# A change to a kernel

A Trainium2 kernel in raw Bass. Each change is traced through the code before it is run; then its result is given, and at the end why.

## The inputs

From the reference program:

~~~python
D_MODEL = 2048
BATCH = 1
SEQ = 256
DEPTH = 2
CHUNK = 64
MIX_A = D_MODEL
MIX_B = D_MODEL
MIX = MIX_A + MIX_B
H_A = 8
DV_A = MIX_A // H_A
DK_A = DV_A // 2
QK_A = H_A * DK_A
H_B = 8
DB = MIX_B // H_B
CONV_W = 4
LRU_C = 8.0
EPS = 1e-6
SEG_SIZES = [2 * QK_A, MIX_A, MIX_A, MIX_A, H_A, H_A, MIX_B, MIX_B]
SPLIT_AT = [int(s) for s in np.cumsum(SEG_SIZES)[:-1]]
N_IN = int(sum(SEG_SIZES))
DEPTH_2 = 4
N_MIXERS = 3
HEAD_DIM = 128
MIX_WIDTH = (3 * D_MODEL) // 4
MIX_HEADS = MIX_WIDTH // HEAD_DIM
MEM_WIDTH = D_MODEL // 4
MEM_HEADS = MEM_WIDTH // HEAD_DIM
BRANCH_WIDTH = MIX_WIDTH + MEM_WIDTH
N_MEM = 256
GMLP_GROUP = 128
Q_BLOCK = 128
DIFF_HEAD_DIM = HEAD_DIM // 2
REL_BUCKETS = 32
REL_MAX_DIST = 128
NEG = -1e30
A_IN = 2 * MIX_WIDTH + MEM_WIDTH + BRANCH_WIDTH
B_IN = 3 * MIX_WIDTH + MIX_HEADS + MEM_WIDTH + BRANCH_WIDTH
C_IN = 3 * MIX_WIDTH + MEM_WIDTH + BRANCH_WIDTH
N_A = (DEPTH_2 + 2) // 3
N_B = (DEPTH_2 + 1) // 3
N_C = DEPTH_2 // 3
def setup_inputs(seed=0):
    out = dict(first_inputs(seed))
    for name, value in second_inputs(seed + 1).items():
        if name != "x":
            out[name + "_2"] = value
    return out
def setup_inputs(seed=0):
    import zlib
    import numpy as np
    out = dict(_drawn_inputs(seed))
    spreads = {}
    factors = {'i_bias': 8.0,
     'head_norm_g': 4.263,
     'b_a': 8.0,
     'b_x': 8.0,
     'mem_norm_g_2': 8.0,
     'mem_q_norm_g_2': 8.0,
     'mem_k_norm_g_2': 8.0,
     'a_ln_g_2': 5.253,
     'a_ln_b_2': 8.0,
     'b_q_norm_g_2': 8.0,
     'b_k_norm_g_2': 8.0,
     'c_q_norm_g_2': 8.0,
     'c_k_norm_g_2': 7.994,
     'c_subln_g_2': 8.0}
    for name, (base, spread) in spreads.items():
        noise = np.random.default_rng([zlib.crc32(name.encode()), seed]).standard_normal(out[name].shape)
        drawn = base * np.exp(spread * noise) if base else spread * noise
        out[name] = __import__('jax').numpy.asarray(drawn.astype(out[name].dtype))
    for name, factor in factors.items():
        out[name] = (out[name] * factor).astype(out[name].dtype)
    return out
~~~

## The kernel

This version passes the check below. Parts that the changes do not touch are left out, as marked.

~~~python
from contextlib import ExitStack
import concourse.bass as bass
import numpy as np
from concourse import mybir
F32 = mybir.dt.float32
F32R = mybir.dt.float32r
U16 = mybir.dt.uint16
ALU = mybir.AluOpType
ACT = mybir.ActivationFunctionType
AX = mybir.AxisListType
P = 128
D = 2048
S = 256
KT = D // P
CH = 512
NB = 8
KB = KT // NB
RING = 4
LEAD = 3
FIRST = 2
MEM_AT = (0, 3, 5, 7)
TBC = 16
EPS = 1e-6
HA = 8
DV = 256
COL_QK, COL_V, COL_O, COL_ZA = 0, 2048, 4096, 6144
COL_G = 8192
COL_XB = 8208
COL_ZB = 10256
MIXW = 1536
MH = 12
NG, HG, QC, LB, LW, BA, BX, LM = 0, 16, 32, 96, 112, 176, 192, 208
NPAR = 224
NG2, FGN, MQ, MK_, BQ, BK, CQ, CK, CS = 0, 64, 80, 84, 88, 89, 90, 91, 92
NPAR2 = 93
C_ID, C_TRI, C_CAUSAL, C_BLK, C_BMUL, C_ONE = 0, 128, 384, 768, 1152, 1280
N_CONST = C_ONE + 1
def bucket_onehot():
    oh = np.zeros((32, 384), np.float32)
    first = BUCKET_FIRST
    for r in range(383):
        rel = r - 255
        n = abs(rel)
        b = n if n < 8 else 8 + sum(n >= f for f in first)
        oh[(16 if rel > 0 else 0) + b, r] = 1.0
    return oh
BUCKET_FIRST = (12, 16, 23, 32, 46, 64, 91)
# ... lines 48 to 60 left out
class Piece:
    def __init__(self, kind, *, l=0, j=0, h=0, hh=0, m=0, p=0, i=0, a=0, r=0, w=0, grp=0,
                 src=None, dst=None, ready=None, kt0=0, gain=None, rs=None, sub=0, store=None, hn=None,
                 taps=0, bias=0, g=None, two=False, cols=0, weights=None, xt=None, chunk=None, mode=None,
                 bank=None, gives=None, at=None, pt=None, ms=None, to=None, form=None, par=0, emptied=None,
                 order=None, times=None, twin=None, buf=None):
        self.kind = kind
        self.l, self.j, self.h, self.hh, self.m, self.p = l, j, h, hh, m, p
        self.i, self.a, self.r, self.w, self.grp = i, a, r, w, grp
        self.src, self.ready, self.dst, self.kt0, self.gain, self.store = src, ready, dst, kt0, gain, store
        self.rs, self.sub, self.taps, self.bias, self.to = rs, sub, taps, bias, to
        self.two, self.cols, self.weights = two, cols, weights
        self.hn, self.g, self.xt, self.chunk, self.at, self.pt, self.ms = hn, g, xt, chunk, at, pt, ms
        self.mode, self.bank, self.gives = mode, bank, gives
        self.times, self.twin, self.buf = times, twin, buf
        self.form, self.par, self.emptied, self.order = form, par, emptied, order
BANKS = {
    "tp": {"tr": "tp_lo", "t1": "tp_lo"}, "qt": {"tr": "qt_out", "t1": "qt_out"}, "rx": {"nm": "rx_out"},
    "gates_mm": {"nm": "gr_in"}, "gates_col": {"tr": "gc_out"},
    "ms": {"sc": "ms_p"}, "mo": {"nm": "mo_out", "sc": "mo_out"},
    "lgate": {"tr": "lw_out"}, "pt": {"tr": "pt_out"}, "pv": {"nm": "pv_out"}, "pvt": {"t1": "pv_out"}, "lm": {"sc": "lm_exp"},
    "sv": {"sc": "sv_out", "nm": "sv_out"}, "params": {"tr": "par_out"}, "tbias": {"nm": "tb_out"},
    "wst": {"tr": "ws_out", "t1": "ws_out"}, "ct": {"tr": "ct_out"}, "cz": {"tr": "lrz_y"},
}
EMPTIED = {"hn": "hn_out", "vt": "vt_out", "cq": "cq_x", "cx": "cx_x", "mv": "mv_out", "to": "to_out",
           "gt": "gt_out", "zb": "zb_out", "ge": "ge_x", "ox": "ox_out"}
ISSUE, JOIN, LOW = 7, 5, 2
TIMES = {"jn_hi": 2, "jn_lo": 2, "tp_pe": 2, "tp_hi": 2, "tp_lo": 2, "ge_o": 2, "ge_x": 2, "ge_y": 2, "ge_t": 2}
class Plan:
    def __init__(self):
        self.slots = []
        self.at = {}
        self.chunks = 0
        self.blocks = 0
        self.emptier = [None, None]
    def here(self):
        return len(self.slots)
    def piece(self, slot, kind, **kw):
        p = Piece(kind, **kw)
        self.at.setdefault(slot, []).append(p)
        return p
    def empty(self, n):
        self.slots += [None] * n
    def chunk(self, weights, form, src, kind, need=None, order=None, **kw):
        par = self.chunks % 2
        c = Piece("chunk", weights=weights, form=form, src=src, par=par, emptied=self.emptier[par],
                  order=order or range(NB))
        self.chunks += 1
        for i in range(NB):
            self.slots.append((c, i, self.blocks, (need or {}).get(i)))
            self.blocks += 1
        c.done = self.blocks
        e = self.piece(self.here(), kind, chunk=c, **kw)
        self.emptier[par] = (EMPTIED[kind], e)
        return e
    def pair(self, a, b, ends, need=None):
        cs = []
        for weights, form, src, kind, kw in (a, b):
            par = self.chunks % 2
            cs.append(Piece("chunk", weights=weights, form=form, src=src, par=par, emptied=self.emptier[par],
                            order=kw.pop("order", None) or range(NB)))
            self.chunks += 1
        out, start = [], 0
        for end in ends:
            for c, (_, _, _, kind, kw) in zip(cs, (a, b)):
                for i in range(start, end):
                    self.slots.append((c, i, self.blocks, (need or {}).get(i) if c is cs[0] else None))
                    self.blocks += 1
                if end == NB:
                    c.done = self.blocks
                    e = self.piece(self.here(), kind, chunk=c, **kw)
                    self.emptier[c.par] = (EMPTIED[kind], e)
                    out.append((e, self.here()))
            start = end
        return out
    def close(self):
        self.empty(max(self.at) + 1 - self.here())
        count, last, holder, used = {}, {}, {}, {}
        for s in range(self.here()):
# ... lines 140 to 143 left out
            for p in here:
                p.n = count.get(p.kind, 0)
                count[p.kind] = p.n + 1
                p.last = dict(last)
                p.used = dict(used)
                p.prev = {}
                kind = "pvt" if p.kind == "pv" and p.mode == "C" else p.kind
# ... lines 151 to 160 left out
def make_plan():
    pl = Plan()
    def tp(slot, src, ready, dst, kt0, gain):
        return pl.piece(slot, "tp", src=src, ready=ready, dst=dst, kt0=kt0, gain=gain)
    def apart(slot, src, ready, buf):
        q = pl.piece(slot, "apart", src=src, ready=ready, buf=buf)
        pl.piece(slot + ISSUE, "turn", at=q, buf=buf)
        return q
    def xbar(slot, src, ready, dst, kt0, gain, buf, join=JOIN):
        q = apart(slot, src, ready, buf)
        p = pl.piece(slot + join, "join", dst=dst, kt0=kt0, gain=gain, at=q, buf=buf)
        pl.piece(slot + join + LOW, "low", at=p, buf=buf)
        return p
    def tiles(pieces, signal="tp_lo", where=(0, 2, 4, 6)):
        if signal == "tp_lo":
            return {i + h: ("jn_lo" if p.kind == "join" else signal, p, h) for i, p in zip(where, pieces)
                    for h in range(2)}
        return {i: (signal, p) for i, p in zip(where, pieces)}
    def gate_rows(slot, two):
        pl.piece(slot, "gates_row", two=two)
        for r in range(2):
            pl.piece(slot + 2 + 2 * r, "gates_ser", two=two, r=r)
        pl.piece(slot + 6, "gates_sum", two=two)
        if two:
            pl.piece(slot + 8, "gates_exp")
# ... lines 186 to 193 left out
    for j in range(4):
        mem_tp.append(tp(FIRST + (-1, 2, 6, 9)[j], "x%d" % j, ("x_in%d" % j, 16), "y", 4 * j,
                         ("mg", 4 * j, 1)))
        pl.piece(FIRST + 4 * j - (1 if j else -1), "sq", j=j, ready=("x_in%d" % j, 16))
# ... lines 198 to 200 left out
    for i in range(4):
        keys = (("w_mem_kv_2", i, 0, 0), "tok", "y", "hn", dict(rs="m", sub=4))
        values = (("w_mem_kv_2", i, 512, 0), "tok", "y", "vt", dict(rs="m", store=("mv", i)))
        if i == 0:
            _, (hn, _) = pl.pair(values, keys, (2, 4, 6, 8), need=tiles(mem_tp))
        else:
            hn = pl.chunk(*keys[:4], **keys[4])
        pl.piece(pl.here() + 3, "qt", hn=hn, gain=("par2", MK_ + i), dst="kt", store=("mk", i))
        if i:
            pl.chunk(*values[:4], **values[4])
        pl.piece(pl.here() - (1 if i == 0 else 6), "sq", j=i, ready=("tokens_in%d" % i, 16))
        xt.append(tp(pl.here() - (1 if i == 0 else 4), "x%d" % i, ("tokens_in%d" % i, 16), "u", 4 * i,
                     ("par", NG + 4 * i, 1)))
    for l in range(2):
        base = pl.here()
        pl.piece(base + 1, "rs", dst="x")
        pl.piece(base + 5, "rxd")
        pl.piece(base + 6, "rx")
        for j in range(4):
            cq = pl.chunk(("w_in", l, COL_QK + CH * j, 0), "tok", "u", "cq", need=tiles(xt) if j == 0 else None)
            pl.piece(pl.here() + 1, "ct", to="cq", at=cq)
            for r in range(2):
                pl.piece(pl.here() + 2 + r, "conv", to="cq", r=r, l=l, taps=QC + 4 * j)
            pl.piece(pl.here() + 4, "cqs", j=j)
        pl.piece(base + 33, "gates_w", cols=16, weights=("w_in", l, COL_G))
        g = pl.piece(base + 36, "gates_mm", xt=xt[3])
        pl.piece(base + 39, "gates_in", g=g, l=l, two=True)
        gate_rows(base + 40, True)
        pl.piece(base + 47, "spread", l=l)
        pl.piece(base + 51, "gates_col", g=g, two=True)
        ya, lr = [], []
        for p in range(4):
            pl.chunk(("w_in", l, COL_V + CH * p, 0), "tok", "u", "mv")
            pl.chunk(("w_in", l, COL_O + CH * p, 0), "tok", "u", "to")
            pl.chunk(("w_in", l, COL_ZA + CH * p, 0), "tok", "u", "gt")
            s = pl.here()
            for hh in range(2):
                ms = pl.piece(s + 1 + 2 * hh, "ms", l=l, h=2 * p + hh)
                pl.piece(s + 2 + 2 * hh, "mo", ms=ms, l=l, h=2 * p + hh, hh=hh)
            mf = pl.piece(s + 5, "mf", l=l, p=p)
            gain = ("par", l * NPAR + HG + 4 * p, 1)
            ya.append(tp(s + 8, "o", ("mf_out", mf), "y", 12, gain) if p == 3 else
                      xbar(s + 8, "o", ("mf_out", mf), "y", 4 * p, gain, "m"))
        def lru_in(p):
            cx = pl.chunk(("w_in", l, COL_XB + CH * p, 0), "tok", "u", "cx")
            pl.piece(pl.here() + 1, "ct", to="cx", at=cx)
            for r in range(2):
                pl.piece(pl.here() + 2 + r, "conv", to="cx", r=r, l=l, taps=LW + 4 * p, bias=LB + 4 * p)
            c = pl.here() + 1
            c += 4 if p == 0 else 2
            for w in range(2):
                pl.piece(pl.here() + 4 + w if p == 0 else pl.here() - 2 + 2 * w, "wax", w=w)
            pl.piece(c + 1, "cvs")
            for w in range(2):
                pl.piece(c + 3 + w, "lgate", l=l, p=p, w=w)
            pl.piece(c + 5, "lru", l=l, p=p)
            pl.piece(c + 6, "lrq", l=l, p=p)
            pl.piece(c + 6, "lri", l=l, p=p)
            pl.piece(c + 7, "lra", l=l, p=p)
            pl.piece(c + 8, "lrt", l=l, p=p)
            pl.piece(c + 9, "lrs", l=l, p=p)
        def lru_gate(p):
            zb = pl.chunk(("w_in", l, COL_ZB + CH * p, 0), "tok", "u", "zb")
            pl.piece(pl.here() + 3, "cz", at=zb)
            pl.piece(pl.here() + 5, "lrz", l=l, p=p)
            lr.append(pl.piece(pl.here() + 7, "lry", l=l, p=p))
        pl.piece(pl.here() + 5, "load_wax", l=l, p=0)
        lru_in(0)
        for j in range(4):
            pl.chunk(("w_out", l, CH * j, 0), "tok", "y", "ox", j=j, store=False,
                     need=tiles(ya) if j == 0 else None)
        for p in range(4):
            if p:
                pl.piece(pl.here(), "load_wax", l=l, p=p)
                lru_in(p)
            lru_gate(p)
        h0 = pl.here()
        xt = []
        oxs = pl.pair(*((("w_out", l, CH * j, D), "tok", "y", "ox", dict(j=j, store=False)) for j in range(2)),
                      (6, 8), need=tiles(lr, "yb_lo"))
        for j in range(4):
            if j >= 2:
                ox = pl.chunk(("w_out", l, CH * j, D), "tok", "y", "ox", j=j, store=False)
                oxs.append((ox, pl.here()))
            ox, o = oxs[j]
            pl.piece(o, "sq", j=j, ready=("ox_out", ox))
            gain = ("par2", FGN + 4 * j, 1) if l else ("par", NPAR + NG + 4 * j, 1)
            xt.append(tp(o + 1, "x3", ("ox_out", ox), "u", 12, gain) if j == 3 else
                      xbar(o + 1, "x%d" % j, ("ox_out", ox), "u", 4 * j, gain, "u%d" % (j % 2)))
    pl.piece(h0 + 12, "load_fg")
    pl.piece(pl.here() + 1, "rs", dst="f")
    for j in range(4):
        fn = pl.piece(pl.here() + 2 + j, "fnorm", j=j)
        pl.piece(pl.here() + 3 + j, "sq", j=j, ready=("fn_out", fn))
    for i in range(4):
        kind = "ABCA"[i]
        w_in = {"A": ("a_w_in_2", i // 3), "B": ("b_w_in_2", 0), "C": ("c_w_in_2", 0)}[kind]
        col_mq = {"A": 2 * MIXW, "B": 3 * MIXW + MH, "C": 3 * MIXW}[kind]
        col_g = col_mq + 512
        base = pl.here()
        pl.piece(base + 1, "load_kv", i=i)
        need = tiles(xt)
        def gate(grp):
            pl.chunk(w_in + (col_g + CH * grp, 0), "tok", "u", "gt")
        def queries(col, sub, gain, dst, need=None):
            hn = pl.chunk(w_in + (col, 0), "tok", "u", "hn", need=need, rs="x", sub=sub)
            pl.piece(pl.here() + 3, "qt", hn=hn, gain=gain, dst=dst, store=None)
        def attention(mode, grp, slot):
            late = mode == "C"
            heads = []
            for step in range(6):
# ... lines 312 to 318 left out
                if step < 4:
                    h = 4 * grp + step
                    if late:
                        pl.piece(s - 2, "cb", h=h)
                    at = [pl.piece(s, "lm" if mode == "mem" else "lg", mode=mode, j=step, h=h, m=m,
                                   bank="nm" if m else "sc", i=i, gives="lg_l") for m in range(2 if late else 1)]
                    at[0].twin = at[-1]
                    for m, a in enumerate(at):
                        pl.piece(s + 1 + m, "ex", mode=mode, m=m, at=[a])
                    heads.append([at, pl.piece(s + 2, "pr", mode=mode, j=step, at=at), None])
            if late:
                pl.piece(s, "fc")
            fi = pl.piece(s + 2, "fi")
            gain = ("par2", CS, 0) if late else None
            return (tp(s + 4, "o", ("fi_out", fi), "y", 8, gain) if grp == 2 else
                    xbar(s + 3, "o", ("fi_out", fi), "y", 4 * grp, gain, "a" if kind == "A" else "b",
                         4 if grp == 3 else JOIN))
        if kind == "A":
            pl.piece(base + 3, "wst_in", a=i // 3)
            pl.piece(base + 20, "wst", a=i // 3, r=0)
            pl.piece(base + 21, "wst", a=i // 3, r=1)
            for j in range(3):
                pl.chunk(w_in + (MIXW + CH * j, 0), "tok", "u", "ge", to=("vg", j), need=need)
                pl.piece(pl.here() + 1, "lst", a=i // 3, j=j)
                need = None
            pl.piece(base + 3 + 4 * (i == 0), "rs", dst="x", times="f" if i == 0 else None)
            for j in range(3):
                pl.piece(pl.here() + 2 + 2 * j, "ln", a=i // 3, j=j)
            queries(col_mq, 4, ("par2", MQ + i, "mem"), "qt")
            gate(3)
            tm = attention("mem", 3, pl.here() - NB + 4)
            ts = []
            for grp in range(3):
                pl.chunk(w_in + (CH * grp, 0), "tok", "u", "ge", to=("ug", grp))
                gate(grp)
                sv = pl.piece(pl.here() + 1, "sv", grp=grp)
                ts.append(tp(pl.here() + 4, "o", ("sv_out", sv), "y", 8, None) if grp == 2 else
                          xbar(pl.here() + 4, "o", ("sv_out", sv), "y", 4 * grp, None, "a" if grp else "a0"))
        else:
            queries(col_mq, 4, ("par2", MQ + i, "mem"), "qt", need=need)
            pl.piece(base + 3, "rs", dst="x")
            gate(3)
            tm = attention("mem", 3, pl.here() - NB + 4)
            if kind == "B":
                pl.piece(base + 6, "rxd")
                pl.piece(base + 7, "rx")
                pl.piece(base + 6, "gates_w", cols=MH, weights=("b_w_in_2", 0, 3 * MIXW))
                g = pl.piece(base + 9, "gates_mm", xt=xt[3])
                pl.piece(base + 12, "gates_in", g=g, l=2, two=False)
                gate_rows(base + 13, False)
                pl.piece(base + 21, "gates_col", g=g, two=False)
                pl.piece(base + 21, "spread", l=2)
            ts = []
            sub, gq, gk = (4, BQ, BK) if kind == "B" else (8, CQ, CK)
            for grp in range(3):
                queries(CH * grp, sub, ("par2", gq, kind), "qt")
                queries(MIXW + CH * grp, sub, ("par2", gk), "kt")
                pl.chunk(w_in + (2 * MIXW + CH * grp, 0), "tok", "u", "vt", rs="x", store=None)
                h = pl.here()
                gate(grp)
                if kind == "B" and grp:
                    pl.piece(h - 4, "spread_in", grp=grp)
                ts.append(attention(kind, grp, h - 3 if kind == "B" else h - 4))
        need = tiles([ts[0], ts[1], tm, ts[2]])
        order = [0, 1, 2, 3, 6, 7, 4, 5]
        xt = []
        oxs = pl.pair(*((("w_out_2", i, CH * j, 0), "tok", "y", "ox", dict(j=j, store=i == 3, order=order))
                        for j in range(2)), (6, 8), need=need)
        for j in range(4):
            if j >= 2:
                ox = pl.chunk(("w_out_2", i, CH * j, 0), "tok", "y", "ox", j=j, store=i == 3)
                oxs.append((ox, pl.here()))
            ox, o = oxs[j]
            if i < 3:
                pl.piece(o, "sq", j=j, ready=("ox_out", ox))
                gain = ("par2", NG2 + 16 * (i + 1) + 4 * j, 1)
                xt.append(tp(o + 1, "x3", ("ox_out", ox), "u", 12, gain) if j == 3 else
                          xbar(o + 1, "x%d" % j, ("ox_out", ox), "u", 4 * j, gain, "u%d" % (j % 2)))
    return pl.close()
def log1p_poly(x, s, s2, acc, step, parts=(0, 1, 2)):
# ... lines 399 to 413 left out
def program(nc, A, out):
    pl = make_plan()
    V, SC_E, T, G = nc.vector, nc.scalar, nc.tensor, nc.gpsimd
    with ExitStack() as ctx:
        def sb(name, shape, dt=F32):
            return ctx.enter_context(nc.sbuf_tensor(name, shape, dt))
        def bank(name, n):
            return ctx.enter_context(nc.psum_tensor(name, [P, n, 512], F32))
        sems = {}
        def sem(name):
            if name not in sems:
                sems[name] = ctx.enter_context(nc.semaphore(name))
            return sems[name]
        RAW = sb("weights_raw", [P, RING, KB, CH])
        WH = sb("weights_hi", [P, RING, KB, CH], F32R)
        WL = sb("weights_lo", [P, RING, KB, CH], F32R)
        ACTS = {"u": (sb("u_hi", [P, KT, S], F32R), sb("u_lo", [P, KT, S], F32R)),
                "y": (sb("y_hi", [P, KT, S], F32R), sb("y_lo", [P, KT, S], F32R))}
        X = sb("x_rows", [P, 2, D])
        CST = sb("constants_sb", [P, N_CONST])
        PAR = sb("params_one", [P, 2 * NPAR])
        PAR2 = sb("params_two", [P, NPAR2])
        PARQ = sb("query_gains", [P, NPAR2])
        SM = sb("smalls", [P, 256])
        with nc.sbuf_tensor("qk_rounded", [P, 4096], F32R) as QKR:
            with nc.sbuf_tensor("work_rounded", [P, 13824], F32R) as WR:
                pass
        QKB = sb("qk_tiles", [P, 4096])
        W = sb("work", [P, 13824])
        ACC = bank("acc", 4)
        TR = bank("tr", 2)
        SCB = bank("sc", 1)
        NMB = bank("nm", 1)
        rwd = nc.dram_tensor("row_scratch", [3, MH, S], F32).ap()
        kvd = nc.dram_tensor("kv_scratch", [4, 2, P, 1024], F32).ap()
        tbd = nc.dram_tensor("bias_scratch", [MH, TBC, 384], F32).ap()
        def view(t, at, *dims):
            n = int(np.prod(dims))
            v = t[:, at:at + n]
            if len(dims) == 2:
                v = v.rearrange("p (a b) -> p a b", b=dims[1])
            if len(dims) == 3:
                v = v.rearrange("p (a b c) -> p a b c", b=dims[1], c=dims[2])
            return v
        ID = CST[:, C_ID:C_ID + P]
        ONE = CST[:, C_ONE:C_ONE + 1].to_broadcast([P, P])
        TZ = view(W, 0, 2, 512)
        XT = view(W, 0, 2, 512)
        SZ = view(W, 1024, 2, 512)
        O = view(W, 2048, 2, 512)
        JK = view(W, 3072, 512)
        VB4 = view(W, 3584, 2, 2, 257)
        TO = view(W, 4612, 2, 512)
        E = view(W, 5636, 384)
        PTM = view(W, 6020, 384)
        XP = view(W, 6404, 4, 259)
        CV = view(W, 7440, 4, 256)
        TRB = view(W, 9488, 4, 256)
        TIB = view(W, 10512, 4, 256)
        SQB = view(W, 11536, 4, 256)
        ZT = view(W, 12560, 4, 256)
        ROWS_L = view(W, 10512, 7, 256)
        RSP_L = view(W, 8464, HA, 256)
        WGR_L = view(W, 8464, KT, 16)
        QT = view(W, 3584, 4, 256)
        KTB = view(W, 4608, 4, 256)
        VB = view(W, 5632, 2, 512)
        WGR_B = view(W, 5632, KT, 16)
        WGH = ACTS["y"][0][:, 0:8].rearrange("p k (a b) -> p (k a) b", b=P)
        WGL = WGH[:, :, 64:P]
        SQ = view(W, 6656, 2, 512)
        NBUF = view(W, 7680, 2, 512)
        LBM = [view(W, 8704, 384), view(W, 12560, 384)]
        PB = [view(W, 9216, 512), view(W, 9728, 512)]
        PTB = view(W, 10240, 512)
        BT = [view(W, 10752, 256), view(W, 11008, 256)]
        BM = [view(W, 11264, 384), view(W, 11776, 384)]
        ROWS_B = view(W, 11776, 7, 256)
        RSP_B = view(W, 10752, 4, 256)
        TBV = view(W, 12560, 384)
        TBL = view(W, 12160, MH)
        OH = view(W, 12944, 384)
        LNG = view(W, 3584, MIXW)
        LNB = view(W, 5120, MIXW)
        UG = view(W, 4608, 2, 512)
        WS = view(W, 7680, MH, P)
        GX = [view(W, 9728, 512), TZ[:, 0]]
        GT = [view(W, 3072, 512), TZ[:, 1]]
        VG = view(W, 10752, 2, MIXW)
        WAX = view(QKB, 2048, 2, 4, 256)
        WXH, WXL = view(QKR, 0, 2, 4, 256), view(QKR, 2048, 2, 4, 256)
        CVH, CVL = view(WR, 12560, 4, 256), view(WR, 8464, 4, 256)
        FG = view(QKB, 0, D)
        MK = view(QKB, 2048, 4, 256)
        MV = view(QKB, 3072, 2, 512)
        WT = view(QKB, 0, MH, P)
        BSR = view(QKB, 1536, P)
        BST = view(QKB, 1664, MH)
        DG = view(W, 5636, 2, P)
        DG_B = view(W, 9216, 2, P)
        RB = sb("rms_rows", [P, S])
        MGT = sb("mem_gains", [P, 16])
        MGR = view(W, 640, P)
        DECAY = sb("lru_decay", [P, 2, 16])
        APART = {"u0": (W, 8464, 9488), "u1": (W, 10512, 11536), "q": (W, 4612, 12560), "m": (W, 10512, 11536),
                 "a": (W, 6656, 7680), "a0": (W, 8704, 5632), "b": (QKB, 0, 1024)}
        def halves(buf):
            t, a, _ = APART[buf]
            return t[:, a:a + 1024].bitcast(U16)
        def turned(buf):
            t, _, b = APART[buf]
            return t[:, b:b + 1024].bitcast(U16).rearrange("p (b k) -> p b k", k=P)
        def joined(buf):
            t, a, _ = APART[buf]
            return view(t, a, 4, S)
        at = [0]
        def small(n):
            at[0] += n
            return SM[:, at[0] - n:at[0]]
        SSQ = small(8)
        MS = small(2)
        RSTD = {"x": small(2), "m": small(2), "f": small(2)}
        HALF = {"x": small(2), "m": small(2), "f": small(2)}
        SS = small(16)
        PWH = small(16)
        TW = small(16)
        DEN = small(4)
        R4 = small(4)
        R2 = small(4)
        ST_FLAT = small(36)
        ST = ST_FLAT[:, 0:24].rearrange("p (a b) -> p a b", b=6)
        MVS = small(8).rearrange("p (a b) -> p a b", b=2)
        VV = small(4)
        PW4 = small(4)
        SC4 = small(4)
        GC = small(32)
        NMX = small(4)
        SMX = small(4)
        RRS = [small(4), small(4)]
        NLAM = small(1)
        LAMS = small(2)
        MH_ = small(16)
        GB = small(6)
        def wait(eng, name, p):
            if isinstance(p, Piece):
                p = (p.n + 1) * TIMES.get(name, 1)
            if p:
                eng.wait_ge(sem(name), p)
        def ref(eng, r):
            if r is not None and len(r) == 3:
                half(eng, r[0], r[1], r[2])
            elif r is not None:
                wait(eng, r[0], r[1])
        def half(eng, name, p, h):
            eng.wait_ge(sem(name), 2 * p.n + h + 1)
        block = ctx.enter_context(nc.Block())
        def gate_cols(w, raw, cols):
            if cols == MH:
                return w[:, :, 0:MH], raw[:, :, 0:MH]
            return (w[:, :, 0:64].rearrange("p k (g c) -> p k g c", c=32)[:, :, :, 0:HA],
                    raw.rearrange("p k (g c) -> p k g c", c=HA))
        def w_rows(weights, row0, rows, cols):
            name, l, col = weights
            return A[name][l][row0:row0 + rows, col:col + cols]
        def done(p):
            return p.chunk.done
        def param(gain, k):
            if gain[0] == "mg":
                return MGT[:, gain[1] + k:gain[1] + k + 1]
            if gain[0] == "par":
                return PAR[:, gain[1] + k:gain[1] + k + 1]
            c = gain[1] + (k if gain[2] == 1 else 0)
            return PAR2[:, c:c + 1]
        def acc(p):
            return ACC[:, 2 * p.chunk.par:2 * p.chunk.par + 2, :]
        @block.sync
        def _(sp):
# ... lines 591 to 618 left out
        def _(pool):
            G.memset(MH_, -0.5).then_inc(sem("pool_const"), 1)
            pool.wait_ge(sem("x_in1"), 16)
            PR = view(W, 0, 5, P)
# ... lines 623 to 647 left out
            LAMB = view(W, 1024, 256)
# ... lines 649 to 655 left out
            def bias_in(h):
                for a in range(P // TBC):
                    pool.dma_start(BT[h % 2][TBC * a:TBC * a + TBC],
                                   bass.AP(tensor=tbd.tensor, offset=h * TBC * 384 + P - 1 - TBC * a,
                                           ap=[[383, TBC], [1, 256]])).then_inc(sem("bt_in%d" % (h % 2)), 16)
            def spread_in(l, h, dst, heads):
                pool.dma_start(dst, bass.AP(tensor=rwd.tensor, offset=(l * MH + h) * S, ap=[[0, P], [S, heads], [1, S]])
                               ).then_inc(sem("rw_in"), 16)
            def power(src, dst, ready, p, gives, extra=None):
                wait(pool, ready, p)
                G.tensor_tensor(dst, src, MH_[:, 0:src.shape[1]], ALU.pow).then_inc(sem(gives), 1)
            for n in range(pl.here()):
                for p in pl.at[n]:
# ... lines 669 to 671 left out
                    elif k == "hn":
                        power(SS[:, 0:2 * p.sub], PWH[:, 0:2 * p.sub], "hn_ss", p, "hn_pw")
                    elif k == "mf":
                        power(VV, PW4, "mf_v", p, "mf_pw")
                    elif k == "lst" and p.j == 2:
# ... lines 677 to 695 left out
                    elif k == "load_x":
                        wait(pool, "tp_pe", p.last["tp"])
                        wait(pool, "sq_out", p.last["sq"])
                        cs = slice(CH * p.j, CH * p.j + CH)
# ... lines 700 to 716 left out
                    elif k == "spread_in":
                        wait(pool, "lg_l", p.last["lg"])
                        spread_in(2, 4 * p.grp, RSP_B, 4)
                    elif k == "load_wax":
                        wait(pool, "ms_pe", p.last["ms"])
# ... lines 722 to 737 left out
                    elif k == "wst_in":
                        wait(pool, "ox_out", p.last.get("ox"))
                        wait(pool, "jn_lo", p.last.get("low"))
                        pool.dma_start(WS, A["a_w_s_2"][p.a].rearrange("h t s -> t h s")).then_inc(sem("ws_in"), 16)
                        wait(pool, "fn_out", 4)
# ... lines 743 to 757 left out
        def stored(p):
            n_ = 0
            for q in ("qt", "vt"):
                r = p.last.get(q)
                while r is not None:
                    n_ += bool(r.store)
                    r = r.last.get(q)
            return n_
        @block.scalar
        def _(act):
            def split_first(h):
                act.wait_ge(sem("loaded0" if h else "loaded_first"), 16)
                SC_E.activation(WH[:, 0, h], RAW[:, 0, h], ACT.Copy).then_inc(sem("hi_done" if h else "hi_first"), 1)
            def split(b):
                act.wait_ge(sem("loaded%d" % (b % RING)), 16 * (b // RING + 1))
                if b >= RING:
                    act.wait_ge(sem("mm_done"), b - RING + 1)
                SC_E.activation(WH[:, b % RING], RAW[:, b % RING], ACT.Copy).then_inc(sem("hi_done"), 1)
            steps = [0]
            def step(ins):
                steps[0] += 1
                ins.then_inc(sem("act_step"), 1)
                act.wait_ge(sem("act_step"), steps[0])
            def tanh(dst, src, **kw):
                return SC_E.activation(dst, src, ACT.Tanh, **kw)
# ... lines 783 to 785 left out
            for n in range(pl.here()):
# ... lines 787 to 792 left out
                for p in pl.at[n]:
# ... lines 794 to 813 left out
                    elif k == "apart":
# ... lines 815 to 821 left out
                        else:
                            wait(act, "jn_lo", last.get(("low", p.buf)))
                        for t in range(2):
                            src = (XT[:, t] if p.src == "xt" else O[:, t] if p.src == "o" else
# ... lines 826 to 829 left out
                    elif k == "join":
# ... lines 831 to 839 left out
                        for h in range(2):
# ... lines 841 to 848 left out
                            i.then_inc(sem("jn_hi"), 1)
                    elif k == "tp":
                        if p.n == 0:
                            act.wait_ge(sem("mg_out"), 1)
# ... lines 853 to 875 left out
                    elif k == "qt":
                        wait(act, "qt_pe", p)
                        wait(act, "lg_pe", last.get("lg"))
                        wait(act, "lm_pe", last.get("lm"))
                        if p.store or p.dst == "kt":
                            wait(act, "kv_st", 16 * stored(p))
                        dst = QT if p.dst == "qt" else KTB
# ... lines 883 to 887 left out
                        i.then_inc(sem("qt_out"), 1)
                        if p.store:
                            wait(act, "qt_out", p)
                            act.dma_start(kvd[p.store[1], 0], view(W, 4608, 1024)).then_inc(sem("kv_st"), 16)
                    elif k == "vt":
                        act.wait_ge(sem("mm_done"), done(p))
# ... lines 894 to 898 left out
                        i.then_inc(sem("vt_out"), 1)
                        if p.store:
                            wait(act, "vt_out", p)
                            act.dma_start(kvd[p.store[1], 1], view(W, 5632, 1024)).then_inc(sem("kv_st"), 16)
                    elif k == "tbias":
                        act.wait_ge(sem("tb_pe"), 1)
# ... lines 905 to 934 left out
                    elif k == "gates_row":
                        R = ROWS_L if p.two else ROWS_B
# ... lines 937 to 957 left out
                        act.wait_ge(sem("mm_done"), done(p))
                        wait(act, "rs_hr", last["rs"])
                        wait(act, "gt_out", last.get("gt"))
                        wait(act, "ge_o", last.get("ge"))
                        wait(act, "ct_pe", last.get("ct"))
                        wait(act, "cz_pe", last.get("cz"))
                        for t in range(2):
                            i = tanh(TZ[:, t], acc(p)[:, t], scale=HALF["x"][:, t:t + 1])
                        i.then_inc(sem("gt_t"), 1)
                    elif k == "ms":
                        wait(act, "ms_arg", p)
                        wait(act, "gc_out", last["gates_col"])
                        SC_E.activation(E[:, 0:256], E[:, 0:256], ACT.Exp, scale=-1.0, bias=GC[:, p.h:p.h + 1])
                        SC_E.activation(E[:, 256:384], E[:, 256:384], ACT.Exp, scale=-1.0,
                                        bias=GC[:, 8 + p.h:9 + p.h]).then_inc(sem("ms_exp"), 1)
                    elif k == "wax":
                        act.wait_ge(sem("wax_in"), 32 * (p.n // 2 + 1))
                        wait(act, "ms_pe", last["ms"])
                        wait(act, "lw_pe", last.get("lgate"))
                        SC_E.activation(WXH[:, p.w], WAX[:, p.w], ACT.Copy).then_inc(sem("wx_hi"), 1)
                    elif k == "cvs":
                        wait(act, "cx_c", last["cx"])
                        wait(act, "yb_lo", last.get("lry"))
                        if p.n == 0:
                            act.wait_ge(sem("tb_st"), 16)
                        SC_E.activation(CVH, CV, ACT.Copy).then_inc(sem("cv_hi"), 1)
                    elif k == "lgate":
                        wait(act, "lw_pe", p)
                        wait(act, "ms_arg", last["ms"])
                        wait(act, "lr_out", last.get("lrs"))
                        dst = TIB if p.w else TRB
                        c = p.l * NPAR + (BX if p.w else BA) + 4 * p.p
                        for f in range(4):
                            i = tanh(dst[:, f], TR[:, f // 2, (f % 2) * 256:(f % 2) * 256 + 256], scale=0.5,
                                     bias=PAR[:, c + f:c + f + 1])
                        i.then_inc(sem("lw_out"), 1)
                    elif k == "lru":
                        wait(act, "lw_out", last["lgate"])
                        wait(act, "lrz_y", last.get("lrz"))
                        c = p.l * NPAR + LM + 4 * p.p
                        for f in range(4):
                            i = tanh(SQB[:, f], TRB[:, f], scale=PAR[:, c + f:c + f + 1], bias=PAR[:, c + f:c + f + 1])
                        i.then_inc(sem("lr_th"), 1)
                        for f in range(4):
                            d = DECAY[:, p.l, 4 * p.p + f:4 * p.p + f + 1]
                            i = SC_E.activation(TRB[:, f], TRB[:, f], ACT.Exp, scale=d, bias=d)
                        i.then_inc(sem("lr_a"), 1)
                    elif k == "lrq":
                        wait(act, "lr_th", p)
                        SC_E.activation(SQB, SQB, ACT.Sqrt).then_inc(sem("lr_sq"), 1)
                    elif k == "lrz":
                        wait(act, "cz_pe", p)
                        wait(act, "lw_pe", last["lgate"])
                        wait(act, "yb_lo", last.get("lry"))
                        for j in range(2):
                            i = tanh(ZT[:, 2 * j:2 * j + 2], TR[:, j].rearrange("p (a b) -> p a b", b=256), scale=0.5)
                        i.then_inc(sem("lrz_t"), 1)
                    elif k == "lry":
                        wait(act, "lrz_y", last["lrz"])
                        wait(act, "mm_done", p.used.get("y"))
                        SC_E.activation(ACTS["y"][0][:, 4 * p.p:4 * p.p + 4], ZT, ACT.Copy).then_inc(sem("yb_hi"), 1)
# ... lines 1019 to 1035 left out
                    elif k == "ge":
# ... lines 1037 to 1046 left out
                        for t in range(2):
                            act.wait_ge(sem("ge_y"), 2 * p.n + t + 1)
                            tanh(GT[t], GT[t], scale=0.7978845608028654 * 0.044715).then_inc(sem("ge_t"), 1)
                    elif k == "ox" and p.store:
                        cs = slice(CH * p.j, CH * p.j + CH)
                        rows = out[0].rearrange("(t p) d -> p t d", p=P)[:, :, cs]
# ... lines 1053 to 1062 left out
        def _(dve):
            steps = [0]
            def step(ins):
                steps[0] += 1
                ins.then_inc(sem("dve_step"), 1)
                dve.wait_ge(sem("dve_step"), steps[0])
            def split_first(h):
                dve.wait_ge(sem("hi_done" if h else "hi_first"), 1)
                V.tensor_tensor(WL[:, 0, h], RAW[:, 0, h], WH[:, 0, h].bitcast(F32),
                                ALU.subtract).then_inc(sem("lo_done" if h else "lo_first"), 1)
            def split(b):
                dve.wait_ge(sem("hi_done"), b + 1)
                V.tensor_tensor(WL[:, b % RING], RAW[:, b % RING], WH[:, b % RING].bitcast(F32),
                                ALU.subtract).then_inc(sem("lo_done"), 1)
            def stt(dst, a, scalar, b, op0, op1):
                return V.scalar_tensor_tensor(out=dst, in0=a, scalar=scalar, in1=b, op0=op0, op1=op1)
            for n in range(pl.here()):
# ... lines 1080 to 1085 left out
                for p in pl.at[n]:
# ... lines 1087 to 1091 left out
                    elif k == "params":
# ... lines 1093 to 1096 left out
                        PL = PAR[:].rearrange("p (l c) -> p l c", l=2)
# ... lines 1098 to 1101 left out
                        LAMB = view(W, 1024, 4, 64)
# ... lines 1103 to 1110 left out
                    elif k == "params_log":
                        PL = PAR[:].rearrange("p (l c) -> p l c", l=2)
# ... lines 1113 to 1121 left out
                        V.tensor_scalar(NLAM, NLAM, -LAM_INIT, None, ALU.add).then_inc(sem("par_all"), 1)
                    elif k == "tp":
                        hi, lo = ACTS[p.dst]
                        for j in range(4):
# ... lines 1126 to 1135 left out
                            if j % 2:
                                i.then_inc(sem("tp_lo"), 1)
                    elif k == "low":
                        p = p.at
                        hi, lo = ACTS[p.dst]
                        x = joined(p.buf)
                        for h in range(2):
                            half(dve, "jn_hi", p, h)
                            for e in range(2):
# ... lines 1145 to 1148 left out
                                else:
                                    i = stt(lo[:, p.kt0 + j], x[:, j], param(p.gain, j), hf, ALU.mult, ALU.subtract)
                            i.then_inc(sem("jn_lo"), 1)
                    elif k == "rs":
                        wait(dve, "sq_out", last["sq"])
# ... lines 1154 to 1222 left out
                    elif k == "gates_in":
                        wait(dve, "gm_pe", p.g)
                        wait(dve, "rx_out", last["rx"])
                        R = ROWS_L if p.two else ROWS_B
# ... lines 1227 to 1244 left out
                    elif k == "gates_row":
                        R = ROWS_L if p.two else ROWS_B
# ... lines 1247 to 1251 left out
                    elif k == "gates_ser":
                        R = ROWS_L if p.two else ROWS_B
# ... lines 1254 to 1256 left out
                    elif k == "gates_sum":
                        R = ROWS_L if p.two else ROWS_B
# ... lines 1259 to 1285 left out
                                        ).then_inc(sem("ms_arg"), 1)
# ... lines 1287 to 1290 left out
                    elif k == "mo":
                        wait(dve, "mo_pe", p)
                        wait(dve, "to_out", last["to"])
                        if p.hh == 0:
                            wait(dve, "tp_pe", last.get("tp"))
                            wait(dve, "half_in", last.get("apart"))
                        for t, ps in enumerate((NMB, SCB)):
# ... lines 1298 to 1300 left out
                        i.then_inc(sem("mo_out"), 1)
                    elif k == "mf":
                        wait(dve, "mo_out", last["mo"])
                        wait(dve, "gc_out", last["gates_col"])
# ... lines 1305 to 1325 left out
                        for t in range(2):
                            i = stt(O[:, t], O[:, t], HALF["x"][:, t:t + 1], SZ[:, t], ALU.mult, ALU.mult)
                        i.then_inc(sem("mf_out"), 1)
                    elif k == "wax":
                        wait(dve, "wx_hi", p)
# ... lines 1331 to 1356 left out
                    elif k == "lry":
                        wait(dve, "yb_hi", p)
                        V.tensor_tensor(ACTS["y"][1][:, 4 * p.p:4 * p.p + 4], ZT,
                                        ACTS["y"][0][:, 4 * p.p:4 * p.p + 4].bitcast(F32), ALU.subtract).then_inc(sem("yb_lo"), 1)
                    elif k == "ox":
                        end = done(p) == pl.blocks
                        if end:
# ... lines 1364 to 1374 left out
                    elif k == "fnorm":
                        dve.wait_ge(sem("fg_in"), 16)
                        wait(dve, "rs_hr", last["rs"])
                        wait(dve, "tp_pe", last["tp"])
                        wait(dve, "half_in", last["apart"])
                        cs = slice(CH * p.j, CH * p.j + CH)
# ... lines 1381 to 1411 left out
                    elif k == "pr":
                        q = p.at[-1]
                        wait(dve, q.kind + "_exp", q)
                        RR = RRS[p.j % 2]
# ... lines 1416 to 1424 left out
                    elif k == "pv":
                        wait(dve, "pv_pe", p)
                        wait(dve, "pt_r", p.ms)
                        if p.j == 0:
                            wait(dve, "tp_pe", last.get("tp"))
                            wait(dve, "half_in", last.get("apart"))
                        for t in range(2):
# ... lines 1432 to 1479 left out
                    elif k == "wst":
# ... lines 1481 to 1487 left out
                        i.then_inc(sem("ws_out"), 1)
                    elif k == "sv":
                        wait(dve, "sv_pe", p)
                        wait(dve, "tp_pe", last.get("tp"))
                        wait(dve, "half_in", last.get("apart"))
                        wait(dve, "ge_o", last["ge"])
                        for t, ps in enumerate((SCB, NMB)):
                            i = V.tensor_tensor(O[:, t].rearrange("p (a b) -> p a b", b=P),
                                                ps[:, 0].rearrange("p (a b) -> p a b", b=P),
                                                BST[:, 4 * p.grp:4 * p.grp + 4].unsqueeze(2).to_broadcast([P, 4, P]), ALU.add)
                        step(i)
                        step(stt(O, O, 0.5, UG, ALU.mult, ALU.mult))
                        wait(dve, "gt_out", last["gt"])
                        for t in range(2):
                            i = stt(O[:, t], O[:, t], HALF["x"][:, t:t + 1], SZ[:, t], ALU.mult, ALU.mult)
                        i.then_inc(sem("sv_out"), 1)
        @block.tensor
        def _(pe):
            def split3(dst, hi_l, lo_l, hi_r, lo_r, start, stop, **kw):
                T.matmul(dst, hi_l, hi_r, start=start, stop=False, **kw)
                T.matmul(dst, hi_l, lo_r, start=False, stop=False, **kw)
                return T.matmul(dst, lo_l, hi_r, start=False, stop=stop, **kw)
            def warm(count):
                for _ in range(count):
                    T.matmul(SCB[:, 0, 0:P], ID, ID, start=True, stop=True)
            for n in range(pl.here()):
                slot = pl.slots[n]
                if slot:
                    c, i, b, need = slot
                    if i == 0:
                        ref(pe, c.emptied)
                    ref(pe, need)
                    if b == 0:
                        pe.wait_ge(sem("lo_first"), 1)
# ... lines 1522 to 1524 left out
                    if b == pl.blocks - 1:
                        for q in range(2):
                            for t in range(KB):
                                kt = c.order[i] * KB + t
                                cs = slice(q * P, q * P + P)
                                m = split3(ACC[:, 2 * c.par + q], hi[:, kt, cs], lo[:, kt, cs], WH[:, b % RING, t],
                                           WL[:, b % RING, t], False, t == KB - 1)
                            if q == 0:
                                m.then_inc(sem("row_done"), 1)
# ... lines 1534 to 1549 left out
                for p in pl.at[n]:
# ... lines 1551 to 1558 left out
                    elif k == "params":
                        pe.wait_ge(sem("par_in"), 16 * N_PAR_DMA)
                        PR = view(W, 0, 5, P)
# ... lines 1562 to 1628 left out
                    elif k == "mo":
# ... lines 1630 to 1632 left out
                        T.matmul(SCB[:, 0, 0:257], PTM[:, 128:256], VB4[:, 0, p.hh], start=True, stop=False)
                        T.matmul(SCB[:, 0, 0:257], PTM[:, 256:384], VB4[:, 1, p.hh], start=False, stop=True).then_inc(sem("mo_pe"), 1)
                    elif k == "lgate":
                        wait(pe, "cv_lo", last["cvs"])
# ... lines 1637 to 1706 left out
HEAD = 128
LAM_INIT = 0.8 - 0.6 * float(np.exp(-0.3 * 2))
N_PAR_DMA = 26
_INS = ["x", "norm_g", "w_in", "i_bias", "f_bias", "qk_conv", "head_norm_g", "lru_conv_w", "lru_conv_b", "w_a",
# ... lines 1711 to 1714 left out
def kernel(**inputs):
# ... lines 1716 to 1722 left out
    for name, a in given.items():
        arrays[f"in_{name}_dram"] = a
        args[name] = nc.dram_tensor(f"in_{name}_dram", a.shape, mybir.dt.from_np(a.dtype), kind="ExternalInput").ap()
    out = nc.dram_tensor("out_dram", (1, S, D), F32, kind="ExternalOutput").ap()
# ... lines 1727 to 1730 left out
~~~

## The check

Each version is built for the chip and then run in the instruction-level simulator with its race detector on. The run must end, and the outputs must be finite and agree with the reference within bounds. A version can fail by a data race, a semaphore race, a deadlock, NaN or inf, wrong values, a read of memory that it has not written, or a refusal by the build. The simulator fills memory that was never written with NaN and refuses most reads of bytes that still belong to an earlier tile.

## Change 1, to the kernel above

~~~diff
--- before.py
+++ after.py
@@ -239,8 +239,7 @@
                 pl.piece(s + 2 + 2 * hh, "mo", ms=ms, l=l, h=2 * p + hh, hh=hh)
             mf = pl.piece(s + 5, "mf", l=l, p=p)
             gain = ("par", l * NPAR + HG + 4 * p, 1)
-            ya.append(tp(s + 8, "o", ("mf_out", mf), "y", 12, gain) if p == 3 else
-                      xbar(s + 8, "o", ("mf_out", mf), "y", 4 * p, gain, "m"))
+            ya.append(xbar(s + 8, "o", ("mf_out", mf), "y", 4 * p, gain, "m"))
         def lru_in(p):
             cx = pl.chunk(("w_in", l, COL_XB + CH * p, 0), "tok", "u", "cx")
             pl.piece(pl.here() + 1, "ct", to="cx", at=cx)
@@ -266,9 +265,10 @@
             lr.append(pl.piece(pl.here() + 7, "lry", l=l, p=p))
         pl.piece(pl.here() + 5, "load_wax", l=l, p=0)
         lru_in(0)
-        for j in range(4):
-            pl.chunk(("w_out", l, CH * j, 0), "tok", "y", "ox", j=j, store=False,
-                     need=tiles(ya) if j == 0 else None)
+        pl.pair(*((("w_out", l, CH * j, 0), "tok", "y", "ox", dict(j=j, store=False)) for j in range(2)), (6, 8),
+                need=tiles(ya))
+        for j in range(2, 4):
+            pl.chunk(("w_out", l, CH * j, 0), "tok", "y", "ox", j=j, store=False)
         for p in range(4):
             if p:
                 pl.piece(pl.here(), "load_wax", l=l, p=p)
@@ -352,8 +352,8 @@
                 pl.chunk(w_in + (CH * grp, 0), "tok", "u", "ge", to=("ug", grp))
                 gate(grp)
                 sv = pl.piece(pl.here() + 1, "sv", grp=grp)
-                ts.append(tp(pl.here() + 4, "o", ("sv_out", sv), "y", 8, None) if grp == 2 else
-                          xbar(pl.here() + 4, "o", ("sv_out", sv), "y", 4 * grp, None, "a" if grp else "a0"))
+                ts.append(xbar(pl.here() + (2 if grp == 2 else 4), "o", ("sv_out", sv), "y", 4 * grp, None,
+                               "a" if grp == 1 else "a0"))
         else:
             queries(col_mq, 4, ("par2", MQ + i, "mem"), "qt", need=need)
             pl.piece(base + 3, "rs", dst="x")
~~~

### Trace

1. The diff, hunk by hunk.
   - Hunk 1: the fourth mixer tile (p == 3) leaves the PE path `tp` for `xbar` with buffer "m". It touches `O`, W 10512..11536 (halves, then joined), W 11536..12560 (turned), `y` kt 12..15, and `half_in`, `jn_hi`, `jn_lo`.
   - Hunk 2: the first two `w_out` chunks become a `pair` with ends (6, 8), which affects ACC banks, block order and `need`.
   - Hunk 3: in the A layers, group 2 of `sv` leaves `tp` for `xbar` with buffer "a0" (W 8704..9728 and 5632..6656), starting at here+2.

2. Slots for hunk 1. Let s be `pl.here()` after the three chunks of p = 3. `xbar(s + 8, ...)` puts `apart` at s+8, `turn` at s+15 (ISSUE 7, in the sync loop), `join` at s+13 and `low` at s+15. `lru_in(0)` has its cx chunk in s..s+7, so here = s+8: `ct` at s+9, `conv` at s+10 and s+11, c = s+9+4 = s+13, `wax` at s+12 and s+13, `cvs` at s+14, `lgate` at s+16 and s+17, `lru` at s+18, `lrq` at s+19.

3. Hunk 2: do the blocks and needs line up? The pair runs c0 blocks 0..5 at s+8..s+13, c1 0..5 at s+14..s+19, c0 6,7 at s+20,21 and c1 6,7 at s+22,23. `tiles(ya)` keys 0..7 go to c0 only. Key 6 is ("jn_lo", ya[3], 0) and meets kt 12,13. c1's blocks 6,7 come after c0's on the PE, so they inherit the wait. c1 blocks 0..5 need kt 0..11, already awaited by c0. The two chunks take opposite `par`; c1 waits for the cx or zone emptier recorded at its creation, and chunk j = 2 starts at s+24 after c0's `ox` at s+22. `kw.pop("order", None)` accepts the missing order. Hunk 2 closes.

4. Does the `jn_lo` count still match? `half` waits for 2*p.n + h + 1, with n counted over joins. Each `low` is its join plus LOW = 2 slots, a constant, so lows keep the join order. All four `ya` are now joins, so `tiles` picks "jn_lo" throughout. It holds.

5. Does dropping the `tp` on O lose a guard for O? The next writers of O wait for both: `mo` has `wait(dve, "tp_pe", ...)` and `wait(dve, "half_in", last.get("apart"))`, and `pv` and `sv` have the same pair. The new reader of O is an `apart`, covered by `half_in`. `last["tp"]` in `fnorm` still finds the x3 `tp`.

6. Hunk 3: h = here after group 2's gate. `sv` is at h+1, `apart` at h+2, `join` at h+7, `low` at h+9. The out pair puts c0 block 6 at h+12; order [.., 4, 5] gives kt 8..11, which `4 * grp` = 8 fills, and `tiles` position 6 is ts[2]. `low` at h+9 precedes the need at h+12, and the sync turn at h+9 needs PE progress only a few blocks back, so no wait cycle shows.

7. Hunk 3: is buffer "a0" free? WS spans 7680..9216 and overlaps 8704; it is consumed by `wst` at base+20,21, and group 0 already used "a0". LNB (5120..6656) is used up by `ln`. UG ends at 5632, exactly where the turned half begins. The next user of overlapping bytes is "u0" (8464..9488), written by `apart` at h+15. Its source wait is ("ox_out", ox), raised by DVE `ox` at h+14. DVE is strict FIFO, so `low` at h+9 is finished by then. The next A layer's `wst_in` waits `jn_lo` of the last `low`. The branch for gain None served groups 0 and 1. Hunk 3 closes.

8. Hunk 1: which other names own "m"? TIB is W 10512..11536, the very bytes of `joined("m")`. SQB is 11536..12560, the turned bytes. Writers near by: ACT `lgate` w=1 at s+17 into TIB; ACT `lru` at s+18 into SQB. The turned bytes are consumed on the ACT side by `join` at s+13 (partly left out), and the printed `low` reads `joined`, not `turned`. SQB looks settled if the left-out lines of `join` wait for that read.

9. TIB: is ACT's write at s+17 ordered after DVE's read in `low` at s+15? `low` runs `stt(lo[:, p.kt0 + j], x[:, j], ...)` with `x = joined(p.buf)`. The ACT `lgate` waits are all printed: `lw_pe` p, `ms_arg`, `lr_out`. None is `jn_lo`. So an order would have to come through `lw_pe` or through what ACT waited for earlier.

10. Follow `lw_pe`. PE's `lgate` waits `cv_lo` of `cvs`, which DVE raises at s+14, one slot before `low`. The TR bank turn-over for w=1 waits `lw_out` of w=0, an ACT signal. The `jn_lo` need sits at s+20, after PE's s+17. What remains is the weight stream: PE at s+17 has needed `lo_done` of block s+17.

11. At which DVE slot is that split issued? Those loop lines are left out. LEAD = 3 and RING = 4; ACT's `split(b)` waits `mm_done` b-RING+1, and ISSUE = 7 equals RING + LEAD, which fits splits three slots ahead. Then block s+17 is split at DVE slot s+14, before `low`. Even a lead of two leaves the split ahead of slot s+15's pieces. Only a lead of zero or one would order it.

12. Do ACT's own stops between s+13 and s+17 help? ACT `cvs` waits `cx_c` from the convs, `yb_lo` of the last `lry` if there is one and, in its first piece, `tb_st`. Split of block s+20 waits `mm_done` s+17, hence `lo_done` of block s+16, hence DVE s+13. Nothing there reaches DVE s+15.

13. Did the earlier version cover it? For p = 2 the last "m" `low` lay at its own s+15, well before `cvs` of `lru_in(0)`; `cv_lo` then carried the order. The new `low` falls one slot after `cvs`, so that cover is lost. The Trainium skill's architecture page says engines run independently and unsynchronised access to the same memory is a hazard.

14. Weighing: hunks 2 and 3 look sound. In hunk 1, ACT `lgate` w=1 writes TIB while DVE `low` may still read the same bytes as `joined("m")`, with no printed wait between. The forecast is a data race at W 10512..11536, resting on a split lead of two or more and on the unprinted rest of PE's `lgate`.

Verdict before the run: it fails with a data race (chance of passing: 30 in 100).

### Result

The version failed with a data race.

~~~text
RaceCondition: Single-core race (core 0)
WRITE(work) without proper synchronization with prior op READ(work) which is DVE instruction #597, but this WRITE is only synchronized with DVE instructions through #595.
Prior Instruction I-9621 : DVE TensorScalarPtr wait:S[jn_hi]>=7 out=[dt.float32r@y_lo_set+3072:[[4096, 128], [1, 256]]] in=[dt.float32@work_set+10512:[[13824, 128], [1, 256]], dt.float32@params_one_set+28:[[448, 128], [1, 1]], dt.float32@y_hi_set+3072:[[4096, 128], [1, 256]]] op0=AluOpType.mult reverse0=False op1=AluOpType.subtract reverse1=False apply_transpose=False is_tensor_scalar_addr=False is_scalar_tensor_tensor=True is_tensor_tensor_scan=False negate_second_output=False 
Current Instruction I-3773 : ACT Activation wait:S[ms_arg]>=8 out=[dt.float32@work_set+10512:[[13824, 128], [1, 256]]] in=[dt.float32@tr_set:[[1024, 128], [1, 256]], dt.float32@params_one_set+192:[[448, 128], [1, 1]], 0.5, 0] func=ActivationFunctionType.Tanh 
~~~

## Trying a fix

Step 9 names this fault. The prior read is `low` for p == 3, h = 0 (`jn_hi` >= 7, y_lo+3072 is kt 12); the write is ACT `lgate` w=1 (bias column 192 is `BX`), both at W 10512. ACT must await that `low`'s `jn_lo`.

~~~diff
--- before.py
+++ after.py
@@ -985,4 +985,5 @@
                         wait(act, "lw_pe", p)
                         wait(act, "ms_arg", last["ms"])
+                        wait(act, "jn_lo", last.get("low"))
                         wait(act, "lr_out", last.get("lrs"))
                         dst = TIB if p.w else TRB
~~~

The wait counts both halves of the last `low`, so TIB and, behind it in ACT order, SQB are written after all reads of buffer "m". That `low` at s+15 itself waits only for the ACT `join` at s+13, and the DVE work before it needs ACT only through s+15, ahead of `lgate` at s+16, so no wait cycle shows. Later `lgate` pieces find the count already reached. The remaining risk is a second race in left-out lines or in the third `sv` group, hidden by this one. Chance of passing: 82 in 100.

The patched version passed the check.

The run confirms that with `jn_lo` awaited in `lgate` the race is gone and no second one shows; it was not on a chip. The patch cures the fault and keeps all three hunks, none proven alone. It also holds w = 0, which writes only TRB, outside "m"; a wait for w = 1 alone would do. "Later `lgate` pieces find the count already reached" fails at layer 1's first, whose four joins raise it anew.

## Why change 1 failed

A write must be ordered after the other engine's last read of the same bytes; a wait on an earlier piece of that engine does not reach it. The rule comes from the message and the code. Before the change p = 2's `low` lay at s-9, ahead of the `ms` at s+3 whose `ms_arg` ACT awaits. A chip is exposed too: an early tanh could corrupt `y_lo`.

The trace in hindsight. The forecast was right. Step 9 decided it: it listed the three `lgate` waits and saw that none is `jn_lo`. Step 13 showed that the old cover was lost.

Steps 10 to 12 rested on left-out lines: the rest of PE's `lgate`, the split loop and the bank waits. The guess of a split lead of two or more was the open doubt. The message settles what matters of it: the order reached DVE only through an instruction before the read. Step 14 held hunks 2 and 3 sound, and the patched version passed with both in place.

To carry over. When a tile moves to a path that stages through a shared buffer, list every other view over those bytes and check that the next writer's waits reach the last read on the other engine, since a wait on an earlier piece of that engine no longer covers a read scheduled after it.
